# A change to a kernel

A Trainium2 kernel in raw Bass. Each change is traced through the code before it is run; then its result is given, and at the end why.

## The inputs

From the reference program:

~~~python
D_MODEL = 2048
BATCH = 1
SEQ = 256
DEPTH = 1
BRANCH_WIDTH = 1024
N_BRANCH = 3
GLA_HEADS = 4
GLA_DK = 128
GLA_DV = 256
GLA_RANK = 16
GLA_TAU = 16.0
GLA_CHUNK = 64
SWA_Q_HEADS = 16
SWA_KV_HEADS = 2
SWA_HEAD_DIM = 64
SWA_WINDOW = 128
MOBA_HEADS = 8
MOBA_HEAD_DIM = 128
MOBA_BLOCK = 256
MOBA_TOPK = 3
MOBA_Q_CHUNK = 16
DEEPNORM_ALPHA = (2 * DEPTH) ** 0.25
DEEPNORM_BETA = (8 * DEPTH) ** -0.25
LN_EPS = 1e-5
RMS_EPS = 1e-6
IN_SPLITS = (
    GLA_HEADS * GLA_DK, GLA_HEADS * GLA_DK, GLA_HEADS * GLA_DV, GLA_RANK, BRANCH_WIDTH,
    SWA_Q_HEADS * SWA_HEAD_DIM, SWA_KV_HEADS * SWA_HEAD_DIM, SWA_KV_HEADS * SWA_HEAD_DIM, BRANCH_WIDTH,
    MOBA_HEADS * MOBA_HEAD_DIM, MOBA_HEADS * MOBA_HEAD_DIM, MOBA_HEADS * MOBA_HEAD_DIM, BRANCH_WIDTH,
    N_BRANCH * D_MODEL,
)
VALUE_SEGMENTS = (2, 7, 11)
D_IN = sum(IN_SPLITS)
_first_inputs = first_inputs
_narrow_inputs = first_inputs
MIX_WIDTH = D_MODEL
CONV_CH = MIX_WIDTH // 2
CONV_GROUPS = 8
CHUNK = 64
def setup_inputs(seed=0):
    out = dict(first_inputs(seed))
    for name, value in second_inputs(seed + 1).items():
        if name != "x":
            out[name + "_2"] = value
    for name, value in third_inputs(seed + 2).items():
        if name != "x":
            out[name + "_3"] = value
    return out
def setup_inputs(seed=0):
    import zlib
    import numpy as np
    out = dict(_drawn_inputs(seed))
    spreads = {}
    factors = {'swa_sinks': 3.647, 'b_i_3': 6.288}
    for name, (base, spread) in spreads.items():
        noise = np.random.default_rng([zlib.crc32(name.encode()), seed]).standard_normal(out[name].shape)
        drawn = base * np.exp(spread * noise) if base else spread * noise
        out[name] = __import__('jax').numpy.asarray(drawn.astype(out[name].dtype))
    for name, factor in factors.items():
        out[name] = (out[name] * factor).astype(out[name].dtype)
    return out
~~~

## The kernel

This version passes the check below. Parts that the changes do not touch are left out, as marked.

~~~python
import math
from contextlib import ExitStack, contextmanager
import concourse.bass as bass
from concourse import mybir
import numpy as np
F32 = mybir.dt.float32
F32R = mybir.dt.float32r
I32 = mybir.dt.int32
ALU = mybir.AluOpType
ACT = mybir.ActivationFunctionType
AX = mybir.AxisListType.X
ds = bass.ds
P = 128
S = 256
D = 2048
KT = D // P
CH = 2
TW = 512
RING = 4
AHEAD = RING - 1
# ... lines 21 to 35 left out
CONV_W, SHORT_W, GD_H = 31, 4, 8
# ... lines 37 to 61 left out
MERGE = KT // CH + BW // P // CH
# ... lines 63 to 71 left out
class Count:
    def __init__(self):
        self.n, self.i, self.per = {}, None, {}
    def now(self, sem, k=0):
        v = self.n.get(sem, 0)
        self.n[sem] = v + k
        return v if self.i is None else v + self.i * self.per[sem]
# ... lines 79 to 91 left out
class Section:
    def __init__(self, n, chunks, first, tiles, u0):
        self.n, self.chunks, self.first, self.tiles, self.u0 = n, chunks, first, tuple(tiles), u0
    def more(self, it):
        return it * (2 * self.chunks // RING)
    def chunk(self, u, c):
        return self.first + (u ^ self.u0) * self.chunks + c
# ... lines 99 to 101 left out
def plan_weights():
    first = [("aqk", 2), ("av", 2), ("bq", 2), ("bkv", 1), ("cqk", 4), ("cv", 2), ("ag", 2), ("bg", 2),
             ("cg", 2), ("merge", 12), ("wo", 4)]
    second = [("cvg0", 2), ("cvg1", 2), ("qkv", 6), ("z", 2), ("wout2", 4),
              ("gu", 2 * D_FF2 // TW), ("down2", 4)]
    third = [("qkm", 3), ("qi", 1), ("vm", 2), ("qkc", 2), ("vc", 1), ("qka", 3), ("va", 2), ("om", 2),
             ("wout3", 4), ("up3", D_FF3 // TW), ("down3", 4)]
    order = first + second + third
    tiles, plan, widths, landed, u0 = [0, 0], {}, [], [], 0
    for name, n in order:
        chunks = {"down2": D_FF2 // P // CH, "down3": D_FF3 // P // CH}.get(name, KT // CH)
        plan[name] = Section(n, chunks, len(widths), tiles, u0)
        total = n * (chunks + BW // P // CH) if name == "merge" else n * chunks
        for c in range(total):
            widths.append(WIDTHS.get(name, TW))
            before = landed[-RING] if len(landed) >= RING else 0
            landed.append(before + 16)
# ... lines 119 to 125 left out
def tiles_of(eng, sec, unroll=False, opens=False, closes=False):
    n, a, b = sec.n, sec.u0, 1 - sec.u0
    pairs = n // 2 - closes
    alone = pairs if unroll else min(1, pairs) if opens else 0
# ... lines 130 to 143 left out
def build(nc, I, out):
    plan, widths, landed = plan_weights()
    ctx = ExitStack()
    with ctx:
        free = [-(-nc.sbuf_base // 32) * 32]
        def sb(name, shape, dt=F32, at=None):
            if at is None:
# ... lines 151 to 155 left out
        ring = sb("ring", [P, RING, CH, TW])
        w_hi = sb("w_hi", [P, RING, CH, TW], F32R)
        w_lo = sb("w_lo", [P, RING, CH, TW], F32R)
# ... lines 159 to 177 left out
        h_hi, h_lo = rounded("h_hi", 16384, RING, CH, S), rounded("h_lo", 18432, RING, CH, S)
# ... lines 179 to 193 left out
        ps = ctx.enter_context(nc.psum_tensor("ps", [P, 8, 512], F32))
        def area(at, *shape, of=arena):
# ... lines 196 to 200 left out
            elif len(shape) == 3:
# ... lines 202 to 277 left out
        sig = ln_gb[:, 0, 0:2 * TW].rearrange("p (t n) -> p t n", t=2)
        m_tok = ln_gb[:, 0, 2 * TW:4 * TW].rearrange("p (t n) -> p t n", t=2)
        m_tok_r = ln_r[:, 2 * TW:4 * TW].rearrange("p (t n) -> p t n", t=2)
        m_bias = ln_gb[:, 1, 0:3 * TW].rearrange("p (b n) -> p b n", b=3)
# ... lines 282 to 303 left out
        d_lm, d_xs = area(4096, 8, P), area(5120, 8, P)
# ... lines 305 to 307 left out
        d_tt, d_tt_r, d_t = area(8192, 16, P), area(8192, 16, P, of=arena_r), area(10240, 16, P)
        d_vn, d_vb = area(12288, 2, 1024), area(2048, 2, 1024)
        d_l, d_at = area(14336, 8, 384), area(17408, 8, 384)
        d_osq, c_sq = area(8192, 8, S), area(14336, 8, S)
        tiny = ln_flat[:, 3328:3328 + 320]
        t_ba = tiny[:, 0:32].rearrange("p (t c) -> p t c", t=2)
        t_e = tiny[:, 32:64].rearrange("p (t c) -> p t c", t=2)
        t_lb, t_x, t_g, t_gc, t_gk, t_gl, t_beta = (
            tiny[:, 64 + 16 * k:80 + 16 * k].rearrange("p (t c) -> p t c", t=2) for k in range(7))
# ... lines 317 to 322 stand in the diff
        y3 = area(0, KT, S)
        e_raw = area(12800, 2, 4, RP + S)
        m3_qk, m3_v, e_bbc = area(8192, 12, S), area(11264, 2, 768), area(18944, 6, S)
        c3_qk, c3_v = area(12800, 8, S), area(14848, 2, 512)
        a3_qk, a3_v, e_gate = area(15872, 12, S), area(8192, 2, 768), area(11264, 6, S)
# ... lines 328 to 391 left out
        def _(sp):
# ... lines 393 to 395 left out
            def load(g, more, pieces):
                if g >= RING:
                    sp.wait_ge(lo_ready[g % RING], g // RING + more)
# ... lines 399 to 403 left out
            def rows(c):
                return slice(c * CH * P, (c + 1) * CH * P)
            def tile_loads(name, w, col, width=TW, second=None, after=None, order=None):
                sec = plan[name]
                for t, u, it in tiles_of(sp, sec, unroll=order is not None):
                    at = held(col + t * width if second is None else col + (u ^ sec.u0) * second + it * width)
                    for c in range(sec.chunks):
                        load(sec.chunk(u, c), sec.more(it), [w[rows(c if order is None else order[c]), ds(at, width)]])
                        if after is not None and t == 0:
# ... lines 413 to 420 left out
            def piece_loads(name, w, pieces):
                sec = plan[name]
                for c in range(sec.chunks):
                    load(sec.first + c, 0, [w[rows(c), col:col + width] for col, width in pieces])
# ... lines 425 to 435 left out
            for j in range(4):
                for b in range(3):
                    gate_at, branch_at = C_MG + b * D + j * TW, j * TW
                    for c in range(MERGE):
                        g, more = sec.first + b * MERGE + c, j * (3 * MERGE // RING)
                        if c < sec.chunks:
                            load(g, more, [w[rows(c), ds(gate_at, TW)]])
                        elif c > sec.chunks:
                            load(g, more, [I["w_branch"][rows(b * (BW // P // CH) + c - sec.chunks), ds(branch_at, TW)]])
                        if b == 0 and c == 2:
                            sp.wait_ge(tile_free[sec.u0], sec.tiles[sec.u0] + 3 * j)
                            for k in range(3):
                                sp.dma_start(m_bias[:, k], I["b_merge"][k:k + 1, ds(branch_at, TW)].to_broadcast([P, TW]))\
# ... lines 449 to 452 left out
            tile_loads("cvg0", w, 0, second=1024)
            tile_loads("cvg1", w, TW, second=1024)
# ... lines 455 to 463 left out
            tile_loads("qkm", w, C_QM)
# ... lines 465 to 472 left out
            tile_loads("up3", I["w_up_3"], 0)
            tile_loads("down3", I["w_down_3"], 0)
            for c in range(4):
                sp.wait_ge(x_cols, 4 * 5 + c + 2)
                sp.dma_start(out.rearrange("(t p) c -> p t c", p=P)[:, :, c * TW:(c + 1) * TW],
                             xtok[:, :, c * TW:(c + 1) * TW]).then_inc(out_written, 16)
# ... lines 479 to 492 left out
        def _(pe):
            n = Count()
            def products(out, left, right, start, stop):
                first = pe.matmul(out, left[0], right[0], start=start, stop=False)
                pe.matmul(out, left[0], right[1], start=False, stop=False)
                return first, pe.matmul(out, left[1], right[0], start=False, stop=stop)
            def chunk(g, more):
                pe.wait_ge(lo_ready[g % RING], g // RING + 1 + more)
# ... lines 501 to 511 stand in the diff
                    x = src(c, s)
                    if kind == "wide":
                        for k in range(CH):
                            for e in range(width // P):
                                first = pe.matmul(ps[:, at + e, :], w_hi[:, s, k, e * P:(e + 1) * P],
# ... lines 517 to 522 stand in the diff
                                                 start=False, stop=(c == chunks - 1 and k == CH - 1))
                        if c == chunks - 1:
                            last.then_inc(tile_done[u], 1)
                        continue
                    if normed_next and c == chunks - 1:
                        for e in range(2):
                            for k in range(CH):
                                wv = [v[:, s, k, 0:width] for v in (w_hi, w_lo)]
                                first, end = products(ps[:, 2 * u + e, 0:width], [v[:, k, e * P:(e + 1) * P] for v in x], wv,
                                                      False, k == CH - 1)
                                if k == 0 and e == 0:
                                    first.then_inc(w_used[(g + c - 1) % RING], 1)
                            end.then_inc((half_done, tile_done[u])[e], 1)
                        if side is not None:
                            next(side)
# ... lines 538 to 543 stand in the diff
                                out, go = ps[:, 2 * u + e // 2, (e % 2) * S:(e % 2) * S + S], go and e % 2 == 0
                                end = end and (e % 2 == 1 or e == width // P - 1)
                                wv = [v[:, s, k, e * P:(e + 1) * P] for v in (w_hi, w_lo)]
                                first, last = products(out, wv, [v[:, k, :] for v in x], go, end)
                            else:
                                out = ps[:, 2 * u + e, 0:width]
                                wv = [v[:, s, k, 0:width] for v in (w_hi, w_lo)]
                                first, last = products(out, [v[:, k, e * P:(e + 1) * P] for v in x], wv, go, end)
                            if k == 0 and e == 0 and g + c > 0:
                                first.then_inc(w_used[(g + c - 1) % RING], 1)
                        if c == chunks - 1 and k == CH - 1:
                            last.then_inc(tile_done[u], 1)
                        if side is not None and (halves or k == CH - 1):
                            next(side)
            def stationary(hi, lo, at=0):
                return lambda c, s: [v[:, at + c * CH:at + (c + 1) * CH, :] for v in (hi, lo)]
            def project(name, kind, src=stationary(x_hi, x_lo), width=TW, side=None, unroll=False, halves=False, norm=False):
                sec = plan[name]
                for t, u, it in tiles_of(pe, sec, unroll or norm or side is not None):
                    pe.wait_ge(tile_free[u], sec.tiles[u] + it)
                    tile(kind, u, sec.chunk(u, 0), sec.more(it), sec.chunks, src, width, side=side, halves=halves,
# ... lines 565 to 568 left out
            def project_opening(name, normed=True, side=None, kind="F"):
                sec, base = plan[name], n.now(xTp_used)
                if normed:
                    pe.wait_ge(tile_free[sec.u0], sec.tiles[sec.u0])
                    keep_clock(sec.u0, 8)
                    transpose_x(range(2), normed)
                    keep_clock(sec.u0, 2)
                else:
                    transpose_x(range(4), normed)
                for t, u, it in tiles_of(pe, sec, side is not None, opens=True):
                    first = isinstance(t, int) and t == 0
                    pe.wait_ge(tile_free[u], sec.tiles[u] + it)
                    tile(kind, u, sec.chunk(u, 0), sec.more(it), sec.chunks, stationary(x_hi, x_lo), TW,
                         (normed, base) if first else None, None if first else side, at=4 * (u ^ sec.u0))
            def in_parts(parts):
                n.now(y_part, 4)
                def src(c, s):
                    pe.wait_ge(y_part, parts[c])
                    at = MIXED2[c] * CH
                    return [v[:, at:at + CH, :] for v in (y_hi, y_lo)]
                return src
            def project_pieces(name, ops, side=None):
# ... lines 591 to 595 left out
                for c in range(sec.chunks):
                    g = sec.first + c
                    chunk(g, 0)
                    for k in range(CH):
                        x = [v[:, c * CH + k, :] for v in (x_hi, x_lo)]
                        banks = set()
                        for kind, col, m, bank, at in ops:
                            w = [v[:, g % RING, k, col:col + m] for v in (w_hi, w_lo)]
                            for e in range(1 if kind == "F" else 2):
                                go = c == 0 and k == 0 and bank not in banks
                                end = c == sec.chunks - 1 and k == CH - 1 and (kind, col, e) == closes[bank]
                                if kind == "F":
                                    first, last = products(ps[0:m, bank, at:at + S], w, x, go, end)
                                else:
                                    first, last = products(ps[:, bank, at + e * m:at + e * m + m],
                                                           [v[:, e * P:(e + 1) * P] for v in x], w, go, end)
                                if not banks and k == 0 and g > 0:
                                    first.then_inc(w_used[(g - 1) % RING], 1)
                                banks.add(bank)
                    if c == sec.chunks - 1:
                        last.then_inc(tile_done[u], 1)
                    if side is not None and c % 2:
                        next(side)
            def transpose_x(groups, normed):
                for g in groups:
                    if normed and (g % 2 == 0 or g == 1):
                        pe.wait_ge(x_cols, n.next(x_cols))
                    elif g % 2 == 0 and not normed:
                        pe.wait_ge(x_landed[g // 2], 16)
                    pe.wait_ge(xTp_used, max(0, n.now(xTp_used, 1) - 3))
                    for k in range(2):
                        for t in range(2):
                            last = pe.transpose(ps[:, 4 + g % 4, k * S + t * P:k * S + (t + 1) * P].bitcast(F32R),
                                                xtok_r[:, t, (2 * g + k) * P:(2 * g + k + 1) * P], ident_r[:])
                    last.then_inc(xTp_ready, 1)
            def attention_steps(seq):
# ... lines 632 to 637 left out
                for s in range(4 * len(seq) + (8 if late else 6)):
# ... lines 639 to 666 left out
                    if s % 4 == (2 if late else 0) and 0 <= g < len(seq):
# ... lines 668 to 673 left out
                        elif g:
# ... lines 675 to 939 left out
            def level_left(f, lv):
# ... lines 941 to 946 left out
                for e in range(2):
                    pe.wait_ge(lm_ready, i + e + 1)
                    for m in range(4):
                        last = pe.matmul(ps[:, 4 + e, m * P:(m + 1) * P], d_lm[:, 4 * e + m], d_t[:, 8 * f + 4 * e + m],
                                         start=True, stop=True)
                    last.then_inc(xp_ready, 1)
            def level_both(f, lv):
                i = (6 * f + lv - 1) * 2
                if (f, lv) == (0, 2):
                    pe.wait_ge(t_ready, 2)
                if (f, lv) in ((0, 4), (1, 5)):
                    pe.wait_ge(vb_ready, f + 1)
                for e in range(2):
                    pe.wait_ge(xs_ready, i + (1, 2)[e])
# ... lines 961 to 971 stand in the diff
                    last = pe.matmul(ps[:, b + h // 4, (h % 4) * P:(h % 4 + 1) * P], left(h), right(h),
                                     start=True, stop=True)
                last.then_inc(vn_mm, 1)
            def output_step(at):
                head = lambda v, t: lambda h: v[:, t, h * P:(h + 1) * P]
                if at == 0:
                    pe.wait_ge(inv_ready, 24)
                    pe.wait_ge(vb_ready, 2)
                    by_head(4, lambda h: d_tt[:, 2 * h], head(d_vb, 0))
# ... lines 981 to 983 left out
                if at == 2:
                    pe.wait_ge(vb_cut, 1)
                    by_head(4, lambda h: d_tt[:, 2 * h + 1], head(d_vb, 1))
# ... lines 987 to 1013 left out
            hidden = lambda c, s: (h_hi[:, s], h_lo[:, s])
# ... lines 1015 to 1046 left out
            for j in range(4):
                for b in range(3):
                    it, g, more = 3 * j + b, sec.first + b * MERGE, j * (3 * MERGE // RING)
                    pe.wait_ge(tile_free[gate], sec.tiles[gate] + it)
                    tile("T", gate, g, more, sec.chunks, stationary(x_hi, x_lo), TW)
# ... lines 1052 to 1055 left out
                    tile("T", branch, g + sec.chunks, more, MERGE - sec.chunks, stationary(y1_hi, y1_lo, 8 * b), TW)
# ... lines 1057 to 1062 left out
            project_opening("cvg0")
            side = second_mixers()
            project("cvg1", "F", side=side, halves=True)
            project("qkv", "F", side=side, halves=True)
            project("z", "F", side=side, halves=True)
            project("wout2", "T", in_parts((1, 1, 2, 2, 3, 3, 4, 4)), side=side, halves=True, norm=True)
            project_opening("gu", kind="wide")
            pe.wait_ge(h_primed, AHEAD)
            project("down2", "T", hidden, norm=True)
            side = third_mixers()
            project_opening("qkm", side=side)
# ... lines 1074 to 1080 left out
            def mixed(c, s):
                pe.wait_ge(y_part, n.now(y_part) + (2, 3, 5, 5, 5, 5, 6, 6)[c])
                at = MIXED[c] * CH
                return [v[:, at:at + CH, :] for v in (y_hi, y_lo)]
            project("wout3", "T", mixed, norm=True)
            project_opening("up3", kind="wide")
            pe.wait_ge(h_primed, 2 * AHEAD)
            project("down3", "T", hidden, norm=True)
        @block.scalar
        def _(act):
# ... lines 1091 to 1094 left out
            for c in range(4):
                act.dma_start(xtok[:, :, c * TW:(c + 1) * TW], I["x"].rearrange("(t p) c -> p t c", p=P)[:, :, c * TW:(c + 1) * TW])\
                   .then_inc(x_landed[c], 16)
            def split(g, more=0, rows=None):
                s, width = g % RING, TW
                if isinstance(more, int):
                    g, more = g + more * RING, 0
                    if g >= len(widths):
                        return
                    width = widths[g]
                act.wait_ge(w_landed[s], landed[g] + more * 16)
                if g >= RING:
                    act.wait_ge(w_used[s], g // RING + more)
                last = act.activation(w_hi[:, s, :, 0:width], ring[:, s, :, 0:width], ACT.Copy)
# ... lines 1109 to 1119 stand in the diff
                            next(side)
# ... lines 1121 to 1127 stand in the diff
                def before(c):
                    if t is None:
                        if 0 < c < 3:
                            take_x(range(2 * c + 2, 2 * c + 4))
                    elif c in (0, 1):
                        take_x(range(2 * c, 2 * c + 2))
                    elif c in (3, 5):
                        take_x(range(c + 1, c + 3))
                    if c == (3 if t is None else 5) and then is not None:
                        then()
                return before if t is None or isinstance(t, int) and t == 0 else None
            def prime_hidden(name):
                for c in range(AHEAD):
                    s = (plan[name].first + c) % RING
                    act.activation(h_hi[:, s], hid[:, c * CH:(c + 1) * CH, :], ACT.Copy).then_inc(h_primed_hi, 1)
# ... lines 1143 to 1150 left out
            def gates(name, dst, func, width=TW):
                sec = plan[name]
                per = width // P
                for t, u, it in tiles_of(act, sec):
                    splits(sec, u, it)
# ... lines 1156 to 1159 left out
            def exp_steps(seq):
# ... lines 1161 to 1165 left out
                for s in range(4 * len(seq) + (8 if late else 6)):
                    g, u = (s - 2) // 4, (s - 2) % 4
                    if u < 2 and 0 <= g < len(seq):
# ... lines 1169 to 1173 left out
                        for t, (c0, c1) in enumerate(((0, P), (P, 384))):
# ... lines 1175 to 1177 left out
                            if sink is not None:
# ... lines 1179 to 1250 left out
            def hi_part3(ready, a, b):
                if ready is not None:
# ... lines 1253 to 1298 left out
            for g in range(AHEAD):
                split(g)
                if g < 2:
                    take_x(range(2 * g, 2 * g + 2))
            def at_start(t):
                taken = opening(None)
                def before(c):
                    if t == 0:
                        taken(c)
                    elif c == 6:
                        act.wait_ge(par_landed, 16 * len(params))
                        act.activation(alr_hi[:], alr_w, ACT.Copy).then_inc(alr_hi_ready, 1)
                return before
            for t, u, it in tiles_of(act, plan["aqk"], True):
                splits(plan["aqk"], u, it, before=at_start(t))
            side = first_mixers()
            pass_by("av", "bq", unroll=True, side=side)
            pass_by("bkv", side=side, every=2)
            pass_by("cqk", "cv", unroll=True, side=side)
            q = 0
            for name in ("ag", "bg", "cg"):
                for t, u, it in tiles_of(act, plan[name], True):
                    splits(plan[name], u, it, side=side)
# ... lines 1322 to 1334 left out
            for j in range(4):
                for b in range(3):
                    g, more = sec.first + b * MERGE + AHEAD, j * (3 * MERGE // RING)
                    for c in range(sec.chunks):
                        if c + AHEAD == sec.chunks - 1:
                            new = g - AHEAD + sec.chunks
                            act.wait_ge(lo_ready[new % RING], new // RING + more)
                            act.dma_start(ring[:, new % RING],
                                          I["w_branch"][b * BW:b * BW + CH * P, ds(j * TW, TW)].rearrange(row, p=P))\
                               .then_inc(w_landed[new % RING], 16)
                        split(g + c, more)
# ... lines 1346 to 1349 left out
                    for c in range(sec.chunks, MERGE):
                        split(g + c, more)
# ... lines 1352 to 1358 left out
            for t, u, it in tiles_of(act, plan["wo"], True):
                splits(plan["wo"], u, it, before=before_wo if t == 0 else None)
# ... lines 1361 to 1363 left out
            def hidden_gate(name):
                sec = plan[name]
                for t, u, it in tiles_of(act, sec, opens=True, closes=True):
# ... lines 1367 to 1369 left out
                    splits(sec, u, it, before=opening(t))
# ... lines 1371 to 1380 left out
            def conv_inputs(f, side=None):
                sec = plan[f"cvg{f}"]
                for t, u, it in tiles_of(act, sec, True):
                    splits(sec, u, it, before=opening(t, ba_rounded) if f == 0 else None, side=side, halves=True)
# ... lines 1385 to 1390 left out
            def second_mixers():
                for at in range(1000):
# ... lines 1393 to 1403 left out
                    for f in range(2):
# ... lines 1405 to 1408 left out
                        if at == (105, 121)[f]:
                            act.wait_ge(t_turned, f + 1)
                            act.activation(d_t[:, 8 * f:8 * f + 8].rearrange("p a b -> p (a b)"),
# ... lines 1412 to 1431 left out
            def level_middle(f, lv):
                i = (6 * f + lv - 1) * 2
                for e in range(2):
                    act.wait_ge(xp_ready, i + e + 1)
                    act.activation(d_xs[:, 4 * e:4 * e + 4].rearrange("p a b -> p (a b)"), ps[:, 4 + e, :],
# ... lines 1437 to 1485 left out
            for t, u, it in tiles_of(act, sec, True):
                splits(sec, u, it, side=side, halves=True)
# ... lines 1488 to 1493 left out
            for t, u, it in tiles_of(act, sec, True):
                splits(sec, u, it, side=side, halves=True)
# ... lines 1496 to 1505 left out
            for t, u, it in tiles_of(act, sec, True):
                splits(sec, u, it, before=norm_rows if t == 0 else None, side=side, halves=True)
# ... lines 1508 to 1513 left out
            pass_by("down2", hidden=True, unroll=True)
# ... lines 1515 to 1521 left out
            for t, u, it in tiles_of(act, plan["qkm"], True):
                splits(plan["qkm"], u, it, before=opening(t, third_rows), side=side if t else None)
            pass_by("qi", "vm", "qkc", "vc", "qka", "va", unroll=True, side=side)
            sec = plan["om"]
            for t, u, it in tiles_of(act, sec, True):
                splits(sec, u, it, side=side)
# ... lines 1528 to 1536 left out
            sec = plan["up3"]
            for t, u, it in tiles_of(act, sec, opens=True, closes=True):
# ... lines 1539 to 1541 left out
                splits(sec, u, it, before=opening(t))
# ... lines 1543 to 1553 left out
            pass_by("down3", hidden=True, unroll=True)
            ln_roots()
        @block.vector
        def _(dve):
# ... lines 1558 to 1561 left out
            def tt(o, a, b, op):
                return dve.tensor_tensor(o, a, b, op)
# ... lines 1564 to 1570 left out
            def constants():
# ... lines 1572 to 1594 left out
                for c in (0, 2):
                    tt(ndist[:, c * P:(c + 1) * P], pi, pj, ALU.subtract)
                link(tt(ndist[:, P:S], pi, pj, ALU.subtract))
# ... lines 1598 to 1608 left out
            def split(g, more=0, rows=None):
                s, width = g % RING, TW
                if isinstance(more, int):
                    g, more = g + more * RING, 0
                    if g >= len(widths):
                        return
                    width = widths[g]
                dve.wait_ge(hi_ready[s], g // RING + 1 + more)
                last = tt(w_lo[:, s, :, 0:width], ring[:, s, :, 0:width], w_hi[:, s, :, 0:width].bitcast(F32), ALU.subtract)
# ... lines 1618 to 1642 stand in the diff
                return before if isinstance(t, int) and t == 0 else None
            def prime_hidden(name, times):
                for c in range(AHEAD):
                    s = (plan[name].first + c) % RING
                    dve.wait_ge(h_primed_hi, AHEAD * times + c + 1)
                    tt(h_lo[:, s], hid[:, c * CH:(c + 1) * CH, :], h_hi[:, s].bitcast(F32), ALU.subtract)\
                        .then_inc(h_primed, 1)
            def take_x(groups):
                for g in groups:
                    dve.wait_ge(xh_ready, n.next(xh_ready))
                    lo, hi = (v[:, 2 * g:2 * g + 2, :] for v in (x_lo, x_hi))
                    tt(lo, ps[:, 4 + g % 4, :].rearrange("p (a s) -> p a s", a=2), hi.bitcast(F32), ALU.subtract).then_inc(xTp_used, 1)
            def split_y(y, a, b):
                link(dve.tensor_copy(y_hi[:, a:b], y[:, a:b]))
                tt(y_lo[:, a:b], y[:, a:b], y_hi[:, a:b].bitcast(F32), ALU.subtract).then_inc(y_part, 1)
                dve.wait_ge(y_part, n.next(y_part))
            def take(name, dst, kind, width=TW, before=None, side=None):
                sec = plan[name]
                for t, u, it in tiles_of(dve, sec, before is not None or side is not None):
                    splits(sec, u, it, before=before and before(t), side=side)
# ... lines 1663 to 1677 left out
            def attention_steps(seq, scale, mask, y):
# ... lines 1679 to 1692 left out
                def lowered(g, u):
# ... lines 1694 to 1700 left out
                    else:
# ... lines 1702 to 1708 left out
                        elif A.kind == "dsa":
# ... lines 1710 to 1768 left out
            def centred(c):
                for t in range(2):
                    xv = xtok[:, t, c * TW:(c + 1) * TW]
                    last = stt(xv, xv, stat[:, 2 + 2 * t:3 + 2 * t], ln_gb[:, 0, c * TW:(c + 1) * TW], ALU.subtract, ALU.mult)
                last.then_inc(dve_order, 1)
            def scaled(c, parts=1):
                dve.wait_ge(dve_order, n.next(dve_order))
                wide = TW // parts
                for a in range(c * TW, (c + 1) * TW, wide):
                    for t in range(2):
                        xv = xtok[:, t, a:a + wide]
                        last = stt(xv, xv, stat[:, 28 + t:29 + t], ln_gb[:, 1, a:a + wide], ALU.mult, ALU.add)
                    last.then_inc(x_cols, 1)
            def normed_cols(c):
                centred(c)
                scaled(c)
# ... lines 1785 to 1791 stand in the diff
                        stt(xv, xv, ALPHA, ps[:, 2 * u:2 * u + 2, :], ALU.mult, ALU.add).then_inc(tile_free[u], 1)
                        dve.wait_ge(tile_free[u], sec.tiles[u] + it + 1)
                        dve.bn_stats(stat[:, 32 + 6 * t:38 + 6 * t], xv[:, 0])
                        dve.bn_stats(tokc[:, 6 * t:6 * t + 6], xv[:, 1])
                        continue
                    dve.wait_ge(half_done, n.next(half_done))
# ... lines 1798 to 1813 left out
            def third_mixers():
                dve.wait_ge(kif_hi_ready, 1)
                tt(kif_lo[:], kif_w, kif_hi[:].bitcast(F32), ALU.subtract).then_inc(kif_ready, 1)
# ... lines 1817 to 1847 left out
                link(stt(t_lf, t_lf, 0.0, t_ef, ALU.min, ALU.subtract))
                tsc(t_ef, t_lf, -1.0, ALU.mult).then_inc(forget_ready, 1)
                dve.wait_ge(lam_exp, 1)
                link(tt(lam[:, 4:5], lam[:, 3:4], lam[:, 2:3], ALU.subtract))
# ... lines 1852 to 1937 left out
            def conv_step(t, k):
                sec = plan["qkm"]
# ... lines 1940 to 1953 left out
            def lo_part3(k, a, b):
                dve.wait_ge(y3_hi, k)
                tt(y_lo[:, a:b], y3[:, a:b], y_hi[:, a:b].bitcast(F32), ALU.subtract).then_inc(y_part, 1)
            def first_mixers():
# ... lines 1958 to 1970 left out
                link(tt(a_b, a_b, a_e[:, 0], ALU.subtract))
# ... lines 1972 to 1984 left out
                def level_factors(lv):
                    half = 1 << lv
                    before, after = sides(a_b, lv)
                    mid = before[:, :, half - 1:half].to_broadcast([P, 4 * S // (2 * half), half])
                    left, right = sides(a_e[:, lv % 2], lv)
                    tt(left, mid, before, ALU.subtract)
                    tt(right, after, mid, ALU.subtract).then_inc(gla_vec, 1)
# ... lines 1992 to 2066 left out
            def lo_part(p):
                dve.wait_ge(y_hi_ready, p + 1)
                v = y1[:, 4 * p:4 * p + 4, :]
                tt(y1_lo[:, 4 * p:4 * p + 4, :], v, y1_hi[:, 4 * p:4 * p + 4, :].bitcast(F32), ALU.subtract).then_inc(y_split, 1)
            made = constants()
            def at_start(t):
                def before(c):
                    if t == 0 and c in (1, 2):
                        take_x(range(2 * c + 2, 2 * c + 4))
                    elif t == 1 or c > 2:
                        next(made, None)
                return before
            for g in range(AHEAD):
                split(g)
                if g < 2:
                    take_x(range(2 * g, 2 * g + 2))
            take("aqk", a_qk, "F", before=at_start)
# ... lines 2084 to 2086 left out
            tt(alr_lo[:], alr_w, alr_hi[:].bitcast(F32), ALU.subtract).then_inc(alr_ready, 1)
# ... lines 2088 to 2095 left out
            pass_by("bkv", side=side, every=2)
# ... lines 2097 to 2105 left out
            for name in ("ag", "bg", "cg"):
                for t, u, it in tiles_of(dve, plan[name], True):
                    splits(plan[name], u, it, side=side)
# ... lines 2109 to 2117 left out
            def take_merged(j):
                dve.wait_ge(m_hi_ready, j + 1)
                lo, hi = (v[:, 4 * j:4 * j + 4, :].rearrange("p (a b) s -> p a (b s)", a=2) for v in (m_lo, m_hi))
                tt(lo, ps[:, 4:6, :], hi.bitcast(F32), ALU.subtract).then_inc(m_split, 1)
            for j in range(4):
                for b in range(3):
                    it = 3 * j + b
                    for c in range(MERGE):
                        split(sec.first + b * MERGE + c + AHEAD, j * (3 * MERGE // RING))
                        if c == sec.chunks - 1:
                            dve.wait_ge(bias_landed, 48 * (j + 1))
                            dve.wait_ge(tile_done[gate], sec.tiles[gate] + it + 1)
                            tt(sig, ps[:, 2 * gate:2 * gate + 2, :], m_bias[:, b:b + 1].to_broadcast([P, 2, TW]), ALU.add)\
# ... lines 2131 to 2153 left out
            layer_norm("wo", before=before_wo)
            def whole(u, count):
                dve.wait_ge(cross_out, count)
                return tt(f_sg[:, u], ps[:, 4 * u:4 * u + 4, 0:S], f_sg[:, u], ALU.add)
            def hidden_up(name):
                sec = plan[name]
# ... lines 2160 to 2166 stand in the diff
                    else:
                        halves.then_inc(up_whole, 1)
                        dve.wait_ge(up_whole, it + 1)
                        dve.wait_ge(gate_silu, it + 1)
                        tt(hid[:, ds(4 * it, 4), :], f_sg[:, 0], f_sg[:, 1], ALU.mult).then_inc(tile_free[u], 1)
# ... lines 2172 to 2211 left out
            def wide_conv():
                for f in range(2):
                    for p in range(2):
                        before = n.now(wide_order, 2 * CONV_W)
                        for k in range(CONV_W):
                            for e in range(2):
# ... lines 2218 to 2221 left out
                                else:
                                    dve.wait_ge(wide_order, before + 2 * (k - 1) + e + 1)
# ... lines 2224 to 2226 left out
                        dve.wait_ge(wide_order, before + 2 * CONV_W)
            def narrow_step(at):
                if at == 0:
                    dve.wait_ge(ba_hi_ready, 1)
                    tt(ba_lo[:], ba_w, ba_hi[:].bitcast(F32), ALU.subtract).then_inc(ba_ready, 1)
# ... lines 2232 to 2239 left out
                if at == Slots.CUM:
                    dve.wait_ge(gate_act, 1)
                    stt(t_lb, t_ba[:, :, 0:8], 0.0, t_e[:, :, 0:8], ALU.min, ALU.subtract)
# ... lines 2243 to 2270 left out
            def decays(h):
                dve.wait_ge(x2_ready, h + 1)
                x, dt = ps[:, 4, :].rearrange("p (m s) -> p m s", m=2), d_dt[:, h % 2]
                stt(dt[:, :, 0:S], x, t_gk[:, 0, h:h + 1], causalT[:, 0:S].unsqueeze(1).to_broadcast([P, 2, S]),
                    ALU.subtract, ALU.add)
                stt(dt[:, :, S:384], x[:, :, P:S], t_gk[:, 1, h:h + 1], causalT[:, S:384].unsqueeze(1).to_broadcast([P, 2, P]),
                    ALU.subtract, ALU.add).then_inc(dt_ready, 1)
# ... lines 2278 to 2289 left out
            def first_level(f):
                for e in range(2):
                    v = d_tt[:, 8 * f + 4 * e:8 * f + 4 * e + 4]
# ... lines 2293 to 2301 left out
                    dve.wait_ge(sums2_ready, 4)
                for e in range(2):
                    tt(blocks(d_lm[:, 4 * e:4 * e + 4]), lower(2 * f + e), masked(lv), ALU.mult).then_inc(lm_ready, 1)
            def level_result(f, lv):
                i = (6 * f + lv - 1) * 2
                if lv == 1:
# ... lines 2308 to 2316 stand in the diff
                dve.wait_ge(vT_ready, f + 1)
                dve.wait_ge(gate_act, 2)
                for t in range(2):
                    last = tt(d_vb[:, t, TW * f:TW * f + TW].rearrange("p (h c) -> p h c", h=4),
                              ps[:, 6 + t, :].rearrange("p (h c) -> p h c", h=4),
                              t_beta[:, t, 4 * f:4 * f + 4].unsqueeze(2).to_broadcast([P, 4, P]), ALU.mult)
                last.then_inc(vb_ready, 1)
            def output_step(at):
# ... lines 2325 to 2327 left out
                if at == 2:
                    dve.wait_ge(vn_mm, 2)
                    dve.wait_ge(vb_ready, 2)
                    tt(d_vb[:, 1], d_vb[:, 1], flat(6), ALU.subtract).then_inc(vb_cut, 1)
# ... lines 2332 to 2354 left out
            def low_part(a, b, count):
                dve.wait_ge(y2_hi, count)
                tt(y_lo[:, a:b], y2[:, a:b], y_hi[:, a:b].bitcast(F32), ALU.subtract).then_inc(y_part, 1)
# ... lines 2358 to 2363 left out
                    for f in range(2):
                        v = c_acc[:, 4 * f:4 * f + 4]
                        tt(v, v, c_sq[:, 0:1].to_broadcast([P, 4, S]), ALU.mult).then_inc(crs_done, 1)
                if at in (11, 12):
                    low_part(4 * (at - 11), 4 * (at - 11) + 4, at - 9)
# ... lines 2369 to 2375 stand in the diff
                                                   colp[:, :, R_SCW + 3 * k:R_SCW + 3 * k + 3].rearrange("p t a -> p a t"))
                        for g in range(2):
                            dve.memset(c_h[g][:, :, 0:HP], 0.0)
                            last = dve.memset(c_raw[:, g, :, 0:RP], 0.0)
                        link(last)
# ... lines 2381 to 2387 left out
            for name in ("qkv", "z"):
                for t, u, it in tiles_of(dve, plan[name], True):
                    splits(plan[name], u, it, side=side, halves=True)
            layer_norm("wout2", side=side)
            hidden_up("gu")
            layer_norm("down2", hidden=True)
            LAM0 = 0.8 - 0.6 * math.exp(0.0)
# ... lines 2395 to 2401 stand in the diff
            take("qi", i_q, "F", side=side)
            take("vm", m3_v, "T", 384, side=side)
            take("qkc", c3_qk, "F", side=side)
            take("vc", c3_v, "T", side=side)
            take("qka", a3_qk, "F", side=side)
            take("va", a3_v, "T", 384, side=side)
            sec = plan["om"]
            for t, u, it in tiles_of(dve, sec, True):
                splits(sec, u, it, side=side)
                dve.wait_ge(tile_free[u], sec.taken(t)[1])
                v = y3[:, 6 + 3 * t:9 + 3 * t]
                tt(v, v, e_gate[:, 3 * t:3 * t + 3], ALU.mult).then_inc(y3_ready, 1)
            lo_part3(6, 9, 12)
            layer_norm("wout3")
# ... lines 2416 to 2422 stand in the diff
                normed_cols(c)
_INS = [
    "x", "w_in", "gla_w_up", "gla_b", "gla_norm_g", "swa_sinks", "b_merge", "w_branch", "w_o", "ln_g", "ln_b", "w_in_2",
    "conv_dw_w_2", "conv_dw_b_2", "conv_ln_g_2", "conv_ln_b_2", "gdn_conv_w_2", "gdn_A_log_2",
    "gdn_dt_bias_2", "gdn_norm_w_2", "w_out_2", "ln1_g_2", "ln1_b_2", "w_gate_up_2", "w_down_2", "ln2_g_2",
# ... lines 2428 to 2449 left out
~~~

## The check

Each version is built for the chip and then run in the instruction-level simulator with its race detector on. The run must end, and the outputs must be finite and agree with the reference within bounds. A version can fail by a data race, a semaphore race, a deadlock, NaN or inf, wrong values, a read of memory that it has not written, or a refusal by the build. The simulator fills memory that was never written with NaN and refuses most reads of bytes that still belong to an earlier tile.

## Change 1, to the kernel above

~~~diff
--- before.py
+++ after.py
@@ -317,6 +317,8 @@
         t_A = tiny[:, 176:184]
         t_ln = tiny[:, 184:216].rearrange("p (f w t c) -> p f w t c", f=2, w=2, t=2)
         t_gq, t_gw = tiny[:, 216:232].rearrange("p (t c) -> p t c", t=2), tiny[:, 232:233]
+        def every_other(v, lv, odd):
+            return v.rearrange("p (a o b) -> p a o b", o=2, b=1 << lv)[:, :, odd]
         hid = area(0, D_FF3 // P, S)
         f_sg = ln_gb[:, 0, :].rearrange("p (u a s) -> p u a s", u=2, a=4)
         scw = small[:, 288:384].rearrange("p (k c) -> p k c", k=SHORT_W)
@@ -501,11 +503,10 @@
             def tile(kind, u, g, more, chunks, src, width, opens=None, side=None, halves=False, at=0, normed_next=False):
                 for c in range(chunks):
                     s = (g + c) % RING
+                    turning = opens is not None and opens[0] and c in (1, 3, 5)
                     if opens is not None:
                         normed, base = opens
-                        if normed and c in (1, 3, 5):
-                            transpose_x(range(c + 1, c + 3), normed)
-                        elif not normed and c in (2, 4):
+                        if not normed and c in (2, 4):
                             transpose_x(range(c + 2, c + 4), normed)
                         pe.wait_ge(xTp_used, base + c + 1)
                     chunk(g + c, more)
@@ -517,6 +518,8 @@
                                                   x_both[:, c * CH + k].rearrange("p h s -> p (h s)"), start=(c == 0 and k == 0), stop=False)
                                 if k == 0 and e == 0:
                                     first.then_inc(w_used[(g + c - 1) % RING], 1)
+                        if turning:
+                            transpose_x(range(c + 1, c + 3), True)
                         for k in range(CH):
                             for e in range(width // P):
                                 last = pe.matmul(ps[:, at + e, 0:S], w_lo[:, s, k, e * P:(e + 1) * P], x_hi[:, c * CH + k, :],
@@ -538,6 +541,8 @@
                             next(side)
                         continue
                     for k in range(CH):
+                        if turning and k == 1:
+                            transpose_x(range(c + 1, c + 3), True)
                         for e in range(width // P if kind == "F" else 2):
                             go, end = c == 0 and k == 0, c == chunks - 1 and k == CH - 1
                             if kind == "F":
@@ -961,11 +966,11 @@
                     if e == 1:
                         pe.wait_ge(xs_ready, i + 2)
                     for m in range(4 if lv < 6 else 0):
-                        pe.matmul(ps[:, 6 - 2 * e, m * P:(m + 1) * P], d_tt[:, 8 * f + 4 * e + m], d_xs[:, 4 * e + m],
-                                  start=True, stop=True)
+                        pe.matmul(ps[:, 6 - 2 * e, m * P // 2:(m + 1) * P // 2], d_tt[:, 8 * f + 4 * e + m],
+                                  every_other(d_xs[:, 4 * e + m], lv, 0), start=True, stop=True)
                     for m in range(4):
-                        last = pe.matmul(ps[:, 7 - 2 * e, m * P:(m + 1) * P], d_xs[:, 4 * e + m], d_tt[:, 8 * f + 4 * e + m],
-                                         start=True, stop=True)
+                        last = pe.matmul(ps[:, 7 - 2 * e, m * P // 2:(m + 1) * P // 2], d_xs[:, 4 * e + m],
+                                         every_other(d_tt[:, 8 * f + 4 * e + m], lv, 1), start=True, stop=True)
                     last.then_inc(yp_ready, 1)
             def by_head(b, left, right):
                 for h in range(GD_H):
@@ -1109,11 +1114,11 @@
                 if rows is not None:
                     last = act.activation(h_hi[:, s], hid[:, rows:rows + CH, :], ACT.Copy)
                 last.then_inc(hi_ready[s], 1)
-            def splits(sec, u, it, hidden=False, before=None, side=None, every=1, halves=False):
+            def splits(sec, u, it, hidden=False, before=None, side=None, every=1, halves=False, final=False):
                 for c in range(AHEAD, AHEAD + sec.chunks):
                     if before is not None:
                         before(c - AHEAD)
-                    split(sec.chunk(u, c), sec.more(it), c % sec.chunks * CH if hidden else None)
+                    split(sec.chunk(u, c), sec.more(it), c % sec.chunks * CH if hidden and not (final and c >= sec.chunks) else None)
                     if side is not None and (c - AHEAD) % every == every - 1:
                         next(side)
                         if halves:
@@ -1121,7 +1126,7 @@
             def pass_by(*names, hidden=False, unroll=False, side=None, every=1):
                 for name in names:
                     for t, u, it in tiles_of(act, plan[name], unroll):
-                        splits(plan[name], u, it, hidden, side=side, every=every)
+                        splits(plan[name], u, it, hidden, side=side, every=every, final=hidden and t == plan[name].n - 1)
             def root_table():
                 act.activation(stat[:, 62:63], one, ACT.Sqrt)
             def opening(t, then=None):
@@ -1618,25 +1623,28 @@
                 if rows is not None:
                     last = tt(h_lo[:, s], hid[:, rows:rows + CH, :], h_hi[:, s].bitcast(F32), ALU.subtract)
                 last.then_inc(lo_ready[s], 1)
-            def splits(sec, u, it, hidden=False, before=None, side=None, every=1, halves=False):
+            def splits(sec, u, it, hidden=False, before=None, side=None, every=1, halves=False, final=False):
                 for c in range(AHEAD, AHEAD + sec.chunks):
                     if before is not None:
                         before(c - AHEAD)
                     if side is not None and (c - AHEAD) % every == every - 1:
                         next(side)
-                    split(sec.chunk(u, c), sec.more(it), c % sec.chunks * CH if hidden else None)
+                    if not final or c < AHEAD + sec.chunks - 1:
+                        split(sec.chunk(u, c), sec.more(it), c % sec.chunks * CH if hidden and not (final and c >= sec.chunks) else None)
                     if halves and side is not None:
                         next(side)
             def pass_by(*names, side=None, every=1):
                 for name in names:
                     for t, u, it in tiles_of(dve, plan[name]):
                         splits(plan[name], u, it, side=side, every=every)
-            def opening(t):
+            def opening(t, name):
                 def before(c):
                     if c in (0, 1):
                         take_x(range(2 * c, 2 * c + 2))
+                        if c == 0:
+                            split(plan[name].first + AHEAD - 1)
                         normed_cols(c + 1)
-                    elif c == 2:
+                    elif c == 4:
                         normed_cols(3)
                     elif c in (3, 5):
                         take_x(range(c + 1, c + 3))
@@ -1785,7 +1793,7 @@
             def layer_norm(name, hidden=False, before=None, side=None):
                 sec = plan[name]
                 for t, u, it in tiles_of(dve, sec, True):
-                    splits(sec, u, it, hidden, before=before if t == 0 else None, side=side, halves=True)
+                    splits(sec, u, it, hidden, before=before if t == 0 else None, side=side, halves=True, final=t == sec.n - 1)
                     xv = xtok[:, :, t * TW:(t + 1) * TW]
                     if t < sec.n - 1:
                         dve.wait_ge(tile_done[u], sec.tiles[u] + it + 1)
@@ -2160,7 +2168,7 @@
                 for t, u, it in tiles_of(dve, sec, opens=True, closes=True):
                     if isinstance(t, int) and t == sec.n - 2:
                         prime_hidden("down2", 0)
-                    splits(sec, u, it, before=opening(t))
+                    splits(sec, u, it, before=opening(t, "qkm"))
                     halves = whole(u ^ sec.u0, t + 1)
                     if u == sec.u0:
                         halves.then_inc(tile_free[u], 1)
@@ -2308,9 +2316,9 @@
                     dve.wait_ge(t_ready, f + 1)
                 for e in range(2):
                     dve.wait_ge(yp_ready, i + e + 1)
-                    for m, b in ((d_t, 6), (d_tt, 7)) if lv < 6 else ((d_tt, 7),):
-                        v = m[:, 8 * f + 4 * e:8 * f + 4 * e + 4].rearrange("p a b -> p (a b)")
-                        last = tt(v, v, ps[:, b - 2 * e, :], ALU.subtract)
+                    for odd, m, b in ((0, d_t, 6), (1, d_tt, 7))[lv // 6:]:
+                        v = every_other(m[:, 8 * f + 4 * e:8 * f + 4 * e + 4].rearrange("p a b -> p (a b)"), lv, odd)
+                        last = tt(v, v, ps[:, b - 2 * e, 0:TW // 2].rearrange("p (a b) -> p a b", b=1 << lv), ALU.subtract)
                     last.then_inc(inv_ready, 1)
                 dve.wait_ge(inv_ready, i + 2)
             def take_values(f):
@@ -2369,7 +2377,7 @@
             def conv_inputs(f, side=None):
                 sec = plan[f"cvg{f}"]
                 for t, u, it in tiles_of(dve, sec, True):
-                    splits(sec, u, it, before=opening(t) if f == 0 else None, side=side, halves=True)
+                    splits(sec, u, it, before=opening(t, "cvg0") if f == 0 else None, side=side, halves=True)
                     if f == 0 and t == 0:
                         for k in range(SHORT_W):
                             last = dve.tensor_copy(scw[:, k, :].rearrange("p (a t) -> p a t", a=3),
@@ -2395,7 +2403,7 @@
             side = third_mixers()
             sec = plan["qkm"]
             for t, u, it in tiles_of(dve, sec, True):
-                splits(sec, u, it, before=opening(t), side=side if t else None)
+                splits(sec, u, it, before=opening(t, name), side=side if t else None)
                 dve.wait_ge(tile_done[u], sec.taken(t)[1])
                 dve.tensor_copy(e_raw[:, u, :, RP:RP + S],
                                 ps[:, 2 * u:2 * u + 2, :].rearrange("p a (c s) -> p (a c) s", c=2)).then_inc(tile_free[u], 1)
@@ -2416,7 +2424,7 @@
             for t, u, it in tiles_of(dve, plan["up3"], opens=True, closes=True):
                 if isinstance(t, int) and t == plan["up3"].n - 2:
                     prime_hidden("down3", 1)
-                splits(plan["up3"], u, it, before=opening(t))
+                splits(plan["up3"], u, it, before=opening(t, "up3"))
                 whole(u ^ plan["up3"].u0, plan["gu"].n + t + 1).then_inc(tile_free[u], 1)
             layer_norm("down3", hidden=True)
             for c in range(1, 4):
~~~

### Trace

1. Hunks in order.
 - `every_other` helper: strided view with blocks of `1 << lv`, even or odd.
 - PE `tile`: `transpose_x` for c = 1, 3, 5 moves from before the `xTp_used` wait to mid-chunk (`turning`). Banks 4 to 7; `x_cols`, `xTp_used`, `xTp_ready`.
 - PE `level_both`: outputs shrink to 64 columns for each `m` in banks 6-2e and 7-2e; the moving operand is the strided half of `d_xs` or `d_tt`.
 - ACT `splits`/`pass_by`: `final` drops the hidden copy for look-ahead chunks past the section. Touches `h_hi`.
 - DVE `splits`: `final` does the same for `h_lo`, and also skips the last split of the section. Touches `w_lo`, `lo_ready`.
 - DVE `opening(t, name)`: the split `plan[name].first + AHEAD - 1` goes in at c = 0; `normed_cols(3)` moves from c = 2 to c = 4.
 - `layer_norm` passes `final=t == sec.n - 1`.
 - `hidden_up`: `opening(t, "qkm")`. `level_result`: half-width subtractions. `conv_inputs`: `opening(t, "cvg0")`. Section qkm: `opening(t, name)`. up3: `opening(t, "up3")`.

2. Level products. `every_other(d_xs[:, 4 * e + m], lv, 0)` on 128 columns at lv = 1 gives [P, 32, 2], 64 elements; the output slice `m * P // 2:(m + 1) * P // 2` is 64 columns. The four values of `m` fill 256 fp32 columns, half a bank. At lv = 6 the odd view is [P, 1, 64]. In `level_result` the flat view is 512 wide, giving [P, 256/b, b], and `ps[:, b - 2 * e, 0:TW // 2]` split by `1 << lv` has the same shape. `[lv // 6:]` keeps both entries for lv 1 to 5 and only the d_tt entry at 6, as the PE's `range(4 if lv < 6 else 0)` does. Parities agree between the two engines: 0 with d_t, 1 with d_tt. Inputs are one PSUM and one SBUF operand for the subtraction, legal on VectorE. The sizes and pairing close here; whether the untouched halves receive zero depends on `level_left`'s masks, which are partly left out.

3. Moved transposes. Does the PE starve itself? With opening groups 0 and 1 done, c = 0 waits `base + 1`, c = 1 waits `base + 2`, both from DVE `take_x(range(0, 2))` at its c = 0. In chunk 1, between k = 0 and k = 1 (for kind "wide", between the `w_hi` and the `w_lo` products), groups 2 and 3 go to banks 6 and 7. c = 2 waits `base + 3`, from `take_x(range(2, 4))` at DVE c = 1. c = 3 sends groups 4, 5 and c = 5 sends 6, 7. Outputs of the first tile are at banks `2 * u + ...` (0 to 3) or `at = 4 * (u ^ sec.u0)` = 0, so there is no bank overlap with the accumulating group. The reuse wait `n.now(xTp_used, 1) - 3` stays. Nothing here holds up.

4. `x_cols`. The PE waits at g = 0, 1, 2, 4, 6, five waits. The last is in chunk 5. DVE issues `normed_cols(3)` at c = 4, after `take_x` of groups 4, 5 at c = 3. The PE's chunk 5 needs the split made at DVE c = 2 and the `take_x` of groups 4, 5 at c = 3, so it can reach the g = 6 wait, and DVE's `normed_cols(3)` at c = 4 needs only what chunk 3 and earlier produced. Column 0's increments are in left-out lines; the order is compatible.

5. Look-ahead accounting. A section's loop `for c in range(AHEAD, AHEAD + sec.chunks)` on its last tile splits next-section chunks 0, 1, 2 at c = chunks, chunks + 1, chunks + 2. With `final`, DVE skips c = chunks + 2, that is the next section's chunk `first + 2`. Who pays it back? `layer_norm` runs for wo, wout2, down2, wout3 and down3. The followers in `plan_weights` are cvg0, gu, qkm, up3 and nothing. So the debt is `cvg0.first + 2`, `gu.first + 2`, `qkm.first + 2`, `up3.first + 2`; after down3, `g >= len(widths)` would have returned anyway.

6. Debt of cvg0: `opening(t, "cvg0")` at t = 0, c = 0 calls `split(plan["cvg0"].first + 2)`. This matches. The order of `lo_ready` per slot is kept: chunk first + 2 comes before chunk first + 3, which the regular loop splits right after `before(0)`. The PE needs chunks 0 and 1 first, already split. Closed.

7. Debt of gu: `hidden_up("gu")` takes `name` as its parameter with `sec = plan[...]` in left-out lines, but the printed call is `before=opening(t, "qkm")`. With `opens=True` t = 0 is an int, as `before if isinstance(t, int) and t == 0` expects. So at c = 0 DVE calls `split(plan["qkm"].first + 2)`. Its first line is `dve.wait_ge(hi_ready[s], g // RING + 1 + more)` with g in qkm and more = 0.

8. How far off is that count? Between gu.first + 2 and qkm.first + 2 lie all of gu (`2 * D_FF2 // TW` tiles of KT // CH = 8 chunks) and all of down2 (4 tiles of `D_FF2 // P // CH` chunks). Even the smallest two-tile gu alone gives 16 chunks, four trips of the ring. So the awaited value is at least four above what slot s can hold at this time.

9. Can ACT still get there? ACT's `split` for g needs `act.wait_ge(w_used[s], g // RING + more)`, which the PE gives by the first matmul of the chunk after the slot's last use. The PE must pass `chunk(g)` with `pe.wait_ge(lo_ready[g % RING], g // RING + 1 + more)`. For gu.first + 2 that lo split was skipped by `final` in wout2 and is made nowhere else. The PE can run chunks gu.first and gu.first + 1 at most; the first matmul of gu.first + 1 frees the slot of gu.first, so ACT can finish gu.first + 4 and then blocks on the slot of gu.first + 1. SP's `load` also waits on `lo_ready`. `hi_ready` cannot reach a qkm count.

10. DVE therefore stands in the wait, in order, before `normed_cols(1)` and every later split. The PE waits for `lo_ready` of gu.first + 2 or for `x_cols` at g = 2, both owed by DVE; ACT waits for `w_used` owed by the PE. This is a closed cycle, independent of timing.

11. The remaining call: section qkm uses `opening(t, name)` in the DVE body, where `name` is the loop variable of `for name in ("qkv", "z")`, so "z". It would split an old z chunk in place of qkm.first + 2. It lies after the hang. `opening(t, "up3")` matches its debt.

12. Hidden copies: for `final and c >= sec.chunks`, both ACT and DVE drop the wrapped-around `hid` rows, which only serve a next tile that does not exist. ACT's test `t == plan[name].n - 1` uses unrolled integers. Consistent.

13. Weighing: the first layer and the cvg0 opening trace cleanly, and the second layer's level changes agree in size. The wrong section name at gu makes DVE wait for a count that needs its own later work. That stop is certain on every schedule and comes before the wrong name at qkm. A hang at the opening of gu is the forecast, with a build refusal of the strided operands as the small remainder.

Verdict before the run: it deadlocks (chance of passing: 2 in 100).

### Result

The version deadlocked.

~~~text
DeadlockException: Deadlock detected!
simulate(): machine quiescent with 19 timeline(s) still parked — deadlock:
  core 0 I-12287: parked on SemWait { wait: SyncWait { sync_type: semaphore, id: 142, ant_name: Some("x_cols"), wait_mode: sem_ge_imm, wait_value: Some(8), wait_reg: None }, receive_overhead_ns: 12 }
  core 0 I-21713: parked on SemWait { wait: SyncWait { sync_type: semaphore, id: 140, ant_name: Some("xTp_ready"), wait_mode: sem_ge_imm, wait_value: Some(19), wait_reg: None }, receive_overhead_ns: 8 }
  core 0 I-26448: parked on SemWait { wait: SyncWait { sync_type: semaphore, id: 106, ant_name: Some("hi_ready2"), wait_mode: sem_ge_imm, wait_value: Some(181), wait_reg: None }, receive_overhead_ns: 7 }
[cut]
~~~

## Trying a fix

Steps 7 to 10 found this fault. `hi_ready2` at 181 is DVE's split of chunk 722, `qkm.first + 2`. `x_cols` at 8 is the PE's wait at group 2 of gu, and `xTp_ready` at 19 is that group's transposes, awaited by ACT. The message is cut there. Step 11's stale `name` needs mending too.

~~~diff
--- before.py
+++ after.py
@@ -2169,5 +2169,5 @@
                     if isinstance(t, int) and t == sec.n - 2:
                         prime_hidden("down2", 0)
-                    splits(sec, u, it, before=opening(t, "qkm"))
+                    splits(sec, u, it, before=opening(t, name))
                     halves = whole(u ^ sec.u0, t + 1)
                     if u == sec.u0:
@@ -2404,5 +2404,5 @@
             sec = plan["qkm"]
             for t, u, it in tiles_of(dve, sec, True):
-                splits(sec, u, it, before=opening(t, name), side=side if t else None)
+                splits(sec, u, it, before=opening(t, "qkm"), side=side if t else None)
                 dve.wait_ge(tile_done[u], sec.taken(t)[1])
                 dve.tensor_copy(e_raw[:, u, :, RP:RP + S],
~~~

Inside `hidden_up`, `name` is "gu", so DVE makes the split that wout2 skipped, chunk 458, with `hi_ready2` at 115, which ACT reaches without help from the opening. The qkm opening likewise pays down2's debt, so all four debts match their sections. No number of increments and no space changes. The remaining risk is a fault the hang hid after gu, in the hidden copies or the later openings; their order traces cleanly, so it weighs little. Chance of passing: 94 in 100.

The patched version passed the check.

The pass confirms that the two names cure the hang at gu and that all later work agrees; the patched version was not run on a chip. Neither hunk was tested alone, so the one at qkm is not proven by itself. Nothing of the change is given up, and the printed lines show no other place to mend. Giving `xTp_ready` at 19 to ACT rests on left-out lines of its `take_x`.

## Why change 1 failed

The rule, from the code: an in-order wait must not need a count that only later work behind it can give. The earlier kernel was safe because its `splits` skipped nothing and its `opening(t)` split nothing. At qkm the wrong name gives the reverse, a count too low: `z.first + 2` = 410 asks for only 103, long met; but `take_x` there has just waited for `xh_ready`, which ACT raises after its split of chunk 722, so the low count does no harm here. The Trainium skill's page "Debugging Trainium Hangs" lists unsatisfiable semaphore waits as a hang cause, so a chip would hang too (not run).

The trace in hindsight. The forecast was right, and steps 7 to 10 reached the real cause. Steps 5 and 7 decided it.

Step 9 is false at "so ACT can finish gu.first + 4 and then blocks on the slot of gu.first + 1": `before(1)` takes groups 2 and 3 first, so ACT ends with gu.first + 3 and likely parks on `xTp_ready`, in lines left out. Step 10 repeats it in "ACT waits for `w_used` owed by the PE". Of step 10's two PE waits, the message shows `x_cols`.

Step 8's "at least four" holds; the gap is 181 - 115 = 66. Step 2 left the masks open; the patched version's pass settles them. Step 7 is wrong that the `sec` line is left out: `sec = plan[name]` is printed in `hidden_up`. Step 11 is false at "It would split an old z chunk": chunk 410 shares slot 2 with chunk 722, so the call would split whatever slot 2 then holds.

To carry over. When a change makes one loop skip a chunk and a later helper make it up by name, match every skip with its call and check that the name given, or the variable read in that scope, is the section that follows.
